# Channel projection phase: seven rotating PSUM banks for the unit products, and the token input loaded in eight separately signalled slices later in the group

A Trainium2 kernel in raw Bass, reviewed for correctness before it was run.

## The reference

~~~python
import jax
import jax.numpy as jnp
from jax import lax
import numpy as np
D_MODEL = 1024
BATCH = 1
SEQ = 2048
DEPTH = 1
D_MIX = D_MODEL
MLSTM_HEADS = 4
MLSTM_DH = (D_MIX // 2) // MLSTM_HEADS
MLSTM_W = MLSTM_HEADS * MLSTM_DH
GLA_HEADS = 4
GLA_DV = (D_MIX // 2) // GLA_HEADS
GLA_DK = GLA_DV // 2
GLA_WV = GLA_HEADS * GLA_DV
GLA_WK = GLA_HEADS * GLA_DK
GLA_GATE_RANK = 16
GLA_GATE_NORM = 16.0
CONV_WIDTH = 4
MLSTM_CHUNK = 128
GLA_CHUNK = 64
D_PROJ = 4 * MLSTM_W + 2 * MLSTM_HEADS + 2 * GLA_WK + 2 * GLA_WV + GLA_GATE_RANK
N_GROUPS = 4
EXPERTS_PER_GROUP = 8
N_EXPERTS = N_GROUPS * EXPERTS_PER_GROUP
TOP_K = 2
D_EXPERT = D_MODEL // 2
MOE_BLOCK = 256
EPS = 1e-6
kernel_name = 'hymba_mlstm_gla_hmoe'
def rmsnorm(x, g):
    xf = x.astype(jnp.float32)
    y = xf * lax.rsqrt(jnp.mean(xf * xf, axis=-1, keepdims=True) + EPS)
    return (y * g.astype(jnp.float32)).astype(x.dtype)
def head_rmsnorm(h):
    h = h * lax.rsqrt(jnp.mean(h * h, axis=-1, keepdims=True) + EPS)
    return h.reshape(h.shape[0], h.shape[1], -1)
def split_proj(p):
    sizes = [MLSTM_W, MLSTM_W, MLSTM_W, MLSTM_W, MLSTM_HEADS, MLSTM_HEADS,
             GLA_WK, GLA_WK, GLA_WV, GLA_WV, GLA_GATE_RANK]
    offs, acc = [], 0
    for s in sizes[:-1]:
        acc += s
        offs.append(acc)
    return jnp.split(p, offs, axis=-1)
def heads(t, n_heads):
    return t.reshape(t.shape[0], t.shape[1], n_heads, -1)
def to_chunks(t, L):
    B, S = t.shape[0], t.shape[1]
    t = t.reshape((B, S // L, L) + t.shape[2:])
    return jnp.swapaxes(jnp.moveaxis(t, 1, 0), 2, 3)
def from_chunks(y):
    y = jnp.moveaxis(jnp.swapaxes(y, 2, 3), 0, 1)
    B, NC, L = y.shape[0], y.shape[1], y.shape[2]
    return y.reshape((B, NC * L) + y.shape[3:])
def causal_dwconv(u, w, b):
    out = lax.conv_general_dilated(u, w[:, None, :], window_strides=(1,),
                                   padding=[(CONV_WIDTH - 1, 0)],
                                   dimension_numbers=('NWC', 'WIO', 'NWC'),
                                   feature_group_count=u.shape[-1])
    return out + b
def mlstm_chunked(q, k, v, ig, lf):
    B, S, H, dk = q.shape
    dv = v.shape[-1]
    L = MLSTM_CHUNK
    tri = jnp.tril(jnp.ones((L, L), dtype=bool))
    def body(carry, inp):
        C, n, m = carry
        qc, kc, vc, ic, fc = inp
        b = jnp.cumsum(fc, axis=-1)
        logD = jnp.where(tri, b[..., :, None] - b[..., None, :] + ic[..., None, :], -jnp.inf)
        m_inter = b + m[..., None]
        m_j = jnp.maximum(m_inter, jnp.max(logD, axis=-1))
        s = jnp.einsum('bhjd,bhsd->bhjs', qc, kc) * jnp.exp(logD - m_j[..., None])
        a = jnp.exp(m_inter - m_j)
        num = jnp.einsum('bhjs,bhsv->bhjv', s, vc) + a[..., None] * jnp.einsum('bhjd,bhdv->bhjv', qc, C)
        den = jnp.sum(s, axis=-1) + a * jnp.einsum('bhjd,bhd->bhj', qc, n)
        h = num / jnp.maximum(jnp.abs(den), jnp.exp(-m_j))[..., None]
        g = b[..., -1]
        logw = g[..., None] - b + ic
        m_new = jnp.maximum(g + m, jnp.max(logw, axis=-1))
        kw = kc * jnp.exp(logw - m_new[..., None])[..., None]
        decay = jnp.exp(g + m - m_new)
        C_new = decay[..., None, None] * C + jnp.einsum('bhsd,bhsv->bhdv', kw, vc)
        n_new = decay[..., None] * n + jnp.sum(kw, axis=2)
        return (C_new, n_new, m_new), h
    init = (jnp.zeros((B, H, dk, dv), jnp.float32), jnp.zeros((B, H, dk), jnp.float32),
            jnp.zeros((B, H), jnp.float32))
    xs = (to_chunks(q, L), to_chunks(k, L), to_chunks(v, L), to_chunks(ig, L), to_chunks(lf, L))
    _, hs = lax.scan(body, init, xs)
    return from_chunks(hs)
def gla_chunked(q, k, v, la):
    B, S, H, dk = q.shape
    dv = v.shape[-1]
    L = GLA_CHUNK
    tri = jnp.tril(jnp.ones((L, L), dtype=bool))[..., None]
    def body(Sst, inp):
        qc, kc, vc, ac = inp
        Bc = jnp.cumsum(ac, axis=2)
        diff = jnp.where(tri, Bc[:, :, :, None, :] - Bc[:, :, None, :, :], -jnp.inf)
        A = jnp.einsum('bhjc,bhsc,bhjsc->bhjs', qc, kc, jnp.exp(diff))
        o = jnp.einsum('bhjs,bhsv->bhjv', A, vc) + jnp.einsum('bhjc,bhcv->bhjv', qc * jnp.exp(Bc), Sst)
        gL = Bc[:, :, -1, :]
        kd = kc * jnp.exp(gL[:, :, None, :] - Bc)
        S_new = jnp.exp(gL)[..., None] * Sst + jnp.einsum('bhsc,bhsv->bhcv', kd, vc)
        return S_new, o
    init = jnp.zeros((B, H, dk, dv), jnp.float32)
    xs = (to_chunks(q, L), to_chunks(k, L), to_chunks(v, L), to_chunks(la, L))
    _, os_ = lax.scan(body, init, xs)
    return from_chunks(os_)
def parallel_mixer(xn, w_in, conv_w, conv_b, b_gate, w_gla_gate, b_gla_gate, head_norm, w_out):
    f32 = jnp.float32
    Bsz, S, _ = xn.shape
    p = xn @ w_in
    q_m, k_m, v_m, o_m, i_m, f_m, q_g, k_g, v_g, z_g, r_g = split_proj(p)
    qk = jax.nn.silu(causal_dwconv(jnp.concatenate([q_m, k_m], axis=-1), conv_w, conv_b))
    q_m, k_m = jnp.split(qk, 2, axis=-1)
    gates = jnp.concatenate([i_m, f_m], axis=-1).astype(f32) + b_gate.astype(f32)
    ig = gates[..., :MLSTM_HEADS]
    lf = jax.nn.log_sigmoid(gates[..., MLSTM_HEADS:])
    h_m = mlstm_chunked(heads(q_m, MLSTM_HEADS).astype(f32),
                        heads(k_m, MLSTM_HEADS).astype(f32) * (MLSTM_DH ** -0.5),
                        heads(v_m, MLSTM_HEADS).astype(f32), ig, lf)
    la = jax.nn.log_sigmoid((r_g @ w_gla_gate + b_gla_gate).astype(f32)) / GLA_GATE_NORM
    h_g = gla_chunked(heads(q_g, GLA_HEADS).astype(f32) * (GLA_DK ** -0.5),
                      heads(k_g, GLA_HEADS).astype(f32),
                      heads(v_g, GLA_HEADS).astype(f32), heads(la, GLA_HEADS))
    hc = jnp.concatenate([head_rmsnorm(h_m), head_rmsnorm(h_g)], axis=-1)
    gate_out = jnp.concatenate([jax.nn.sigmoid(o_m), jax.nn.silu(z_g)], axis=-1).astype(f32)
    y = hc * head_norm.astype(f32) * gate_out
    return y.astype(xn.dtype) @ w_out
def hier_moe(xn, w_group, b_group, w_expert, b_expert, w_gu, w_down):
    f32 = jnp.float32
    Bsz, S, D = xn.shape
    T = Bsz * S
    xt = xn.reshape(T, D)
    g_logit = (xt @ w_group).astype(f32) + b_group.astype(f32)
    g_prob = jax.nn.softmax(g_logit, axis=-1)
    g_sel = jnp.argmax(g_logit, axis=-1)
    g_gate = jnp.take_along_axis(g_prob, g_sel[:, None], axis=-1)
    e_logit = ((xt @ w_expert).astype(f32) + b_expert.astype(f32)).reshape(T, N_GROUPS, EXPERTS_PER_GROUP)
    e_logit = jnp.take_along_axis(e_logit, g_sel[:, None, None], axis=1)[:, 0]
    top_v, top_i = lax.top_k(e_logit, TOP_K)
    wts = jax.nn.softmax(top_v, axis=-1) * g_gate
    eid = (g_sel[:, None] * EXPERTS_PER_GROUP + top_i).reshape(-1).astype(jnp.int32)
    tid = jnp.repeat(jnp.arange(T, dtype=jnp.int32), TOP_K)
    wflat = wts.reshape(-1)
    order = jnp.argsort(eid)
    se, st, sw = eid[order], tid[order], wflat[order]
    counts = jnp.bincount(eid, length=N_EXPERTS).astype(jnp.int32)
    pcounts = (counts + MOE_BLOCK - 1) // MOE_BLOCK * MOE_BLOCK
    pend = jnp.cumsum(pcounts)
    pstart = pend - pcounts
    start = jnp.cumsum(counts) - counts
    n_assign = T * TOP_K
    pos = pstart[se] + jnp.arange(n_assign, dtype=jnp.int32) - start[se]
    n_blocks = (n_assign + MOE_BLOCK - 1) // MOE_BLOCK + N_EXPERTS
    tok_buf = jnp.full((n_blocks * MOE_BLOCK,), T, jnp.int32).at[pos].set(st)
    w_buf = jnp.zeros((n_blocks * MOE_BLOCK,), f32).at[pos].set(sw)
    blk_exp = jnp.minimum(jnp.searchsorted(pend, jnp.arange(n_blocks, dtype=jnp.int32) * MOE_BLOCK,
                                           side='right'), N_EXPERTS - 1)
    xt_pad = jnp.concatenate([xt, jnp.zeros((1, D), xt.dtype)], axis=0)
    def expert_block(args):
        tok, wb, e = args
        xb = xt_pad[tok]
        gate, up = jnp.split(xb @ w_gu[e], 2, axis=-1)
        yb = (jax.nn.silu(gate) * up) @ w_down[e]
        return yb.astype(f32) * wb[:, None]
    ys = lax.map(expert_block, (tok_buf.reshape(n_blocks, MOE_BLOCK),
                                w_buf.reshape(n_blocks, MOE_BLOCK), blk_exp))
    y = jax.ops.segment_sum(ys.reshape(-1, D), tok_buf, num_segments=T + 1)[:T]
    return y.astype(xn.dtype).reshape(Bsz, S, D)
def setup_inputs(seed: int = 0) -> dict:
    key = jax.random.key(seed)
    ks = jax.random.split(key, 20)
    f32 = jnp.float32
    nrm = lambda k, shape, scale: jax.random.normal(k, shape, f32) * scale
    x = jax.random.normal(ks[0], (BATCH, SEQ, D_MODEL), f32)
    norm_mix = 1.0 + nrm(ks[1], (DEPTH, D_MODEL), 0.02)
    w_in = nrm(ks[2], (DEPTH, D_MODEL, D_PROJ), D_MODEL ** -0.5)
    conv_w = nrm(ks[3], (DEPTH, CONV_WIDTH, 2 * MLSTM_W), CONV_WIDTH ** -0.5)
    conv_b = nrm(ks[4], (DEPTH, 2 * MLSTM_W), 0.02)
    i_bias = nrm(ks[5], (DEPTH, MLSTM_HEADS), 0.1)
    f_bias = jnp.linspace(3.0, 6.0, MLSTM_HEADS, dtype=f32)[None, :] + nrm(ks[6], (DEPTH, MLSTM_HEADS), 0.1)
    b_mlstm_gate = jnp.concatenate([i_bias, f_bias], axis=-1)
    w_gla_gate = nrm(ks[7], (DEPTH, GLA_GATE_RANK, GLA_WK), GLA_GATE_RANK ** -0.5)
    b_gla_gate = nrm(ks[8], (DEPTH, GLA_WK), 0.1)
    head_norm = 1.0 + nrm(ks[9], (DEPTH, D_MIX), 0.02)
    w_out = nrm(ks[10], (DEPTH, D_MIX, D_MODEL), D_MIX ** -0.5)
    norm_ffn = 1.0 + nrm(ks[11], (DEPTH, D_MODEL), 0.02)
    w_group = nrm(ks[12], (DEPTH, D_MODEL, N_GROUPS), D_MODEL ** -0.5)
    b_group = nrm(ks[13], (DEPTH, N_GROUPS), 0.01)
    w_expert = nrm(ks[14], (DEPTH, D_MODEL, N_EXPERTS), D_MODEL ** -0.5)
    b_expert = nrm(ks[15], (DEPTH, N_EXPERTS), 0.01)
    w_gu = nrm(ks[16], (DEPTH, N_EXPERTS, D_MODEL, 2 * D_EXPERT), D_MODEL ** -0.5)
    w_down = nrm(ks[17], (DEPTH, N_EXPERTS, D_EXPERT, D_MODEL), D_EXPERT ** -0.5)
    norm_final = 1.0 + nrm(ks[18], (D_MODEL,), 0.02)
    return {'x': x, 'norm_mix': norm_mix, 'w_in': w_in, 'conv_w': conv_w, 'conv_b': conv_b,
            'b_mlstm_gate': b_mlstm_gate, 'w_gla_gate': w_gla_gate, 'b_gla_gate': b_gla_gate,
            'head_norm': head_norm, 'w_out': w_out, 'norm_ffn': norm_ffn, 'w_group': w_group,
            'b_group': b_group, 'w_expert': w_expert, 'b_expert': b_expert, 'w_gu': w_gu,
            'w_down': w_down, 'norm_final': norm_final}
def reference(x, norm_mix, w_in, conv_w, conv_b, b_mlstm_gate, w_gla_gate, b_gla_gate,
              head_norm, w_out, norm_ffn, w_group, b_group, w_expert, b_expert, w_gu,
              w_down, norm_final):
    h = x
    for l in range(DEPTH):
        h = h + parallel_mixer(rmsnorm(h, norm_mix[l]), w_in[l], conv_w[l], conv_b[l],
                               b_mlstm_gate[l], w_gla_gate[l], b_gla_gate[l], head_norm[l], w_out[l])
        h = h + hier_moe(rmsnorm(h, norm_ffn[l]), w_group[l], b_group[l], w_expert[l],
                         b_expert[l], w_gu[l], w_down[l])
    return rmsnorm(h, norm_final)
_drawn_inputs = setup_inputs
def setup_inputs(seed=0):
    import zlib
    import numpy as np
    out = dict(_drawn_inputs(seed))
    spreads = {}
    factors = {'conv_b': 3.605,
     'head_norm': 2.688,
     'b_group': 22.474,
     'b_expert': 15.99,
     'norm_final': 8.417,
     'norm_ffn': 3.207}
    for name, (base, spread) in spreads.items():
        noise = np.random.default_rng([zlib.crc32(name.encode()), seed]).standard_normal(out[name].shape)
        drawn = base * np.exp(spread * noise) if base else spread * noise
        out[name] = jnp.asarray(drawn.astype(out[name].dtype))
    for name, factor in factors.items():
        out[name] = (out[name] * factor).astype(out[name].dtype)
    return out
~~~

## The kernel before

This version passed the check below.

Parts that the change does not touch are left out, as marked.

~~~python
import math
from contextlib import ExitStack
import concourse.bass as bass
from concourse import mybir
F32 = mybir.dt.float32
F32R = mybir.dt.float32r
I32 = mybir.dt.int32
U32 = mybir.dt.uint32
ALU = mybir.AluOpType
ACT = mybir.ActivationFunctionType
AX_X = mybir.AxisListType.X
P = 128
D = 1024
KC = D // P
T = 2048
NT = T // P
GRP = 512
NG = T // GRP
CPG = GRP // P
H = 4
DV = P
DK = 64
RANK = 16
CW = 4
W = H * DV
D_PROJ = 4 * W + 2 * H + 2 * H * DK + 2 * W + RANK
OFF_QK, OFF_VM, OFF_OM = 0, 2 * W, 3 * W
OFF_I = 4 * W
OFF_F = OFF_I + H
OFF_QKG = OFF_F + H
OFF_VG = OFF_QKG + 2 * H * DK
OFF_ZG = OFF_VG + W
OFF_R = OFF_ZG + W
NE, NGRP, EPG = 32, 4, 8
DE = 512
NBLK = 2 * T // P + NE
YB = NBLK + NT
EPS = 1e-6
SUB = 32
NSUB = P // SUB
VT_CAP = 1e30
NEG = -1e30
TABLES = "natural_log_exp_and_others"
LN_CAP = 2.0 ** 60
C_I, C_F, C_R, C_QKG, C_QK = 0, 32, 64, 80, 80 + 512
C_ALL = C_QK + 1024
def mm3(pe, out, ah, al, bh, bl, first, last):
    pe.matmul(out, ah, bh, start=first, stop=False)
    pe.matmul(out, ah, bl, start=False, stop=False)
# ... lines 50 to 52 left out
def constants(nc, sem, ctx, K):
    def sb(name, shape, dt=F32):
        return ctx.enter_context(nc.sbuf_tensor(name, shape, dt))
# ... lines 56 to 86 left out
def project_tokens(nc, sem, K, x, norm_mix, w_in, head_norm, S):
    ORDER = (OFF_OM, OFF_ZG, OFF_VM, OFF_VG)
    x_v = x.rearrange("b (t p) d -> (b t) p d", p=P)
    with ExitStack() as ctx:
        def sb(name, shape, dt=F32):
            return ctx.enter_context(nc.sbuf_tensor(name, shape, dt))
        def pb(name, shape):
            return ctx.enter_context(nc.psum_tensor(name, shape, F32))
        w_hi = sb("wt_hi", [P, 4, KC, W], F32R)
        w_lo = sb("wt_lo", [P, 4, KC, W], F32R)
        NSTAGE = 4
# ... lines 98 to 133 left out
        with nc.Block() as block:
# ... lines 135 to 146 left out
            def _(sp):
                sp.dma_start(x_in[:, 0, :], x_v[0]).then_inc(x_sem[0], 16)
                with nc.allow_non_contiguous_dma("norm weights by partition"):
                    sp.dma_start(g_mix[:, :], norm_mix.rearrange("l (c p) -> p (l c)", p=P)).then_inc(par_in, 16)
                sp.dma_start(hn[:, :], head_norm.to_broadcast((P, D))).then_inc(par_in, 16)
                sp.dma_start(x_in[:, 1, :], x_v[1]).then_inc(x_sem[1], 16)
                for n in range(4):
                    for k in range(KC):
                        i = n * KC + k
                        if i >= NSTAGE:
                            sp.wait_ge(w_split, i - NSTAGE + 1)
                        sp.dma_start(stage[:, i % NSTAGE, :],
                                     w_in[0, k * P:(k + 1) * P, ORDER[n]:ORDER[n] + W]
                                     ).then_inc(w_in_sem[i % NSTAGE], 16)
                sp.wait_ge(xg_ready, 1)
                sp.dma_start(S["xT"][:, :, 0:P].rearrange("c p t -> p c t"), xg[:, :, :]).then_inc(xT_out, 16)
                def step(t, u, has_next, i):
                    if has_next:
                        if isinstance(t, int) is False:
                            sp.dma_start(x_in[:, u, :], x_v[bass.ds(t + 2, 1)].rearrange("o p d -> (o p) d")
                                         ).then_inc(x_sem[u], 16)
                        sp.wait_ge(xg_ready, t + 2)
                        col = bass.ds(t * P + P, P)
                        sp.dma_start(S["xT"][:, :, col].rearrange("c p t -> p c t"), xg[:, :, :]).then_inc(xT_out, 16)
                    row = bass.ds(t, 1)
                    sp.wait_ge(gate_ready, t + 1)
# ... lines 173 to 180 left out
            def _(act):
                act.preload_act_table_set(TABLES)
                def norm(t, u, n_loaded):
# ... lines 184 to 187 left out
                    act.drain()
                    act.wait_ge(x_sem[u], n_loaded)
                    act.wait_ge(xposed, t)
                    act.activation(xn[:, :], x_in[:, u, :], ACT.Copy, scale=rstd[:, 0:1]).then_inc(xn_ready, 1)
                def hi(t, u):
                    act.wait_ge(xposed, t + 1)
# ... lines 194 to 200 left out
                for i in range(4 * KC):
                    n, k = divmod(i, KC)
                    act.wait_ge(w_in_sem[i % NSTAGE], 16 * (i // NSTAGE + 1))
                    act.activation(w_hi[:, n, k, :], stage[:, i % NSTAGE, :], ACT.Copy,
                                   scale=g_mix[:, k:k + 1]).then_inc(w_hid, 1)
                def step(t, u, has_next, i):
                    if has_next:
                        norm(t + 1, 1 - u, 16 * i + (16 if u == 0 else 32))
                    act.wait_ge(unit, 4 * t + 1)
                    act.wait_ge(gate_half, t)
                    act.activation(e_o[:, :], ps_u[0][:, :], ACT.Exp, scale=-1.0).then_inc(e_ready, 1)
                    act.wait_ge(unit, 4 * t + 2)
                    act.wait_ge(gate_ready, t)
                    act.activation(e_z[:, :], ps_u[1][:, :], ACT.Exp, scale=-1.0).then_inc(e_ready, 1)
                    for n, e in enumerate((e_o, e_z)):
                        act.wait_ge(e_capped, 2 * t + n + 1)
# ... lines 217 to 222 left out
                    act.wait_ge(unit, 4 * t + 3)
                    act.activation(val[:, 0:W], ps_u[2][:, :], ACT.Copy).then_inc(val_ready, 1)
                    act.wait_ge(unit, 4 * t + 4)
                    act.activation(val[:, W:D], ps_u[3][:, :], ACT.Copy).then_inc(val_ready, 1)
                over_tiles(act, step)
            @block.vector
            def _(dve):
                def squares(t, u, n_loaded):
                    dve.wait_ge(x_sem[u], n_loaded)
                    dve.wait_ge(xn_ready, t)
                    dve.tensor_tensor_reduce(sq[:, :], x_in[:, u, :], x_in[:, u, :], 1.0, 0.0, ALU.mult,
# ... lines 234 to 254 left out
                for i in range(4 * KC):
                    n, k = divmod(i, KC)
                    dve.wait_ge(w_hid, i + 1)
                    dve.scalar_tensor_tensor(out=w_lo[:, n, k, :], in0=stage[:, i % NSTAGE, :],
                                             scalar=g_mix[:, k:k + 1], in1=w_hi[:, n, k, :].bitcast(F32),
                                             op0=ALU.mult, op1=ALU.subtract).then_inc(w_split, 1)
                def step(t, u, has_next, i):
                    if has_next:
                        squares(t + 1, 1 - u, 16 * i + (16 if u == 0 else 32))
# ... lines 264 to 278 left out
            def _(pe):
                def xpose(t, u):
# ... lines 281 to 284 left out
                    last.then_inc(xposed, 1)
                def product(t, u, n):
                    pe.wait_ge(w_split, KC * (n + 1))
                    if n == 0:
                        pe.wait_ge(e_ready, 2 * t)
# ... lines 290 to 298 left out
                xpose(0, 0)
                def step(t, u, has_next, i):
                    product(t, u, 0)
                    product(t, u, 1)
# ... lines 303 to 307 left out
def project_channels(nc, sem, K, norm_mix, w_in, conv_w, conv_b, b_gate, w_gla, b_gla, S):
    NU = 13
    NV = 7
    NRES = 2 * NV + 8
    NCONV = 8
    with ExitStack() as ctx:
        def sb(name, shape, dt=F32):
            return ctx.enter_context(nc.sbuf_tensor(name, shape, dt))
        def pb(name, shape):
            return ctx.enter_context(nc.psum_tensor(name, shape, F32))
# ... lines 318 to 334 left out
        vt = th
        res = [sb(f"res{i}", [P, GRP]) for i in range(2)]
        keep_run = sb("keep_run", [P, GRP])
        max_run = sb("max_run", [H, GRP])
        IG, FG, BR, UR, CM, E1, E2, NM = [sb(f"row{i}", [H, GRP]) for i in range(8)]
        m_run = sb("m_run", [H, CPG + 1])
        dec = sb("dec", [H, CPG])
        rT = sb("rT", [RANK, GRP])
        la = sb("la", [P, GRP])
        ex = sb("ex", [P, GRP])
        Bc = sb("Bc", [P, GRP])
        gl = sb("gl", [P, CPG])
        ps_u = [pb(f"pc_u{i}", [P, GRP]) for i in range(4)]
        ps_la = pb("pc_la", [P, GRP])
        par = sem("tc_params")
        zeroed, made = sem("tc_zeroed"), sem("tc_masks")
        w_small_in = sem("tc_w_small")
        w_in_sem, w_hid, w_split = [sem(f"tc_w{i}") for i in range(4)], sem("tc_w_hi"), sem("tc_w_split")
        x_sem, x_hid, x_split = sem("tc_x"), sem("tc_x_hi"), sem("tc_x_split")
        unit, la_done = sem("tc_unit"), sem("tc_la")
        small_in, rT_ready = sem("tc_small"), sem("tc_rT")
        f_abs, f_log, row_args, row_exp = sem("tc_f_abs"), sem("tc_f_log"), sem("tc_row_args"), sem("tc_row_exp")
        z_ready, z_abs, z_log, b_ready = sem("tc_z"), sem("tc_z_abs"), sem("tc_z_log"), sem("tc_B")
        vt_ready, q_sub, gl_ready = sem("tc_vt"), sem("tc_q_sub"), sem("tc_gl")
        cin_ready, acc_ready, th_ready = sem("tc_cin"), sem("tc_acc"), sem("tc_tanh")
        res_ready, res_out = sem("tc_res"), [sem("tc_res_out0"), sem("tc_res_out1")]
        rows_out, gl_out = sem("tc_rows_out"), sem("tc_gl_out")
        def unit_cols(n):
            if n == 0:
                return 0, C_QKG
            if n <= 4:
# ... lines 366 to 373 left out
        W_TOP, W_GATES, W_PAIR, W_CONV = range(0, 5), (5,), ((6, 7), (8,)), range(9, NU)
# ... lines 375 to 379 left out
        with nc.Block() as block:
            @block.gpsimd
            def _(pool):
# ... lines 383 to 389 left out
                pool.memset(keep_run[:, 0:GRP:P], 0.0).then_inc(made, 1)
                pool.memset(max_run[:, 0:GRP:P], NEG).then_inc(made, 1)
                pool.wait_ge(x_split, KC)
                for n in range(1, NU):
                    if n > 4:
                        pool.wait_ge(w_split, n - 3)
                    c, m = unit_cols(n)
                    off = c - C_QK + OFF_QK if n > 4 else c - C_QKG + OFF_QKG
                    pool.dma_start(w_stage(n), w_in[0, :, off:off + m].rearrange("(k p) n -> p k n", p=P)
                                 ).then_inc(w_in_sem[(n - 1) % 4], 16)
            @block.sync
            def _(sp):
                def load_x(g):
                    sp.dma_start(stage[:, :, :], S["xT"][:, :, bass.ds(g * GRP, GRP)].rearrange("c p t -> p c t")
                                 ).then_inc(x_sem, 16)
                load_x(0)
                sp.wait_ge(made, 4)
                with nc.allow_non_contiguous_dma("parameters by channel"):
                    for c, off, n in ((C_I, OFF_I, H), (C_F, OFF_F, H), (C_R, OFF_R, RANK)):
                        sp.dma_start(stage_s[:, :, c:c + n], w_in[0, :, off:off + n].rearrange("(k p) n -> p k n", p=P)
                                     ).then_inc(w_small_in, 16)
                    for w in range(CW):
                        sp.dma_start(cw[:, w, :], conv_w[0, w].rearrange("(m p) -> p m", p=P)).then_inc(par, 16)
                    sp.dma_start(cb[:, :], conv_b.rearrange("l (m p) -> p (l m)", p=P)).then_inc(par, 16)
                    sp.dma_start(bi[:, :], b_gate[:, 0:H].rearrange("l h -> h l")).then_inc(par, 16)
                    sp.dma_start(bf[:, :], b_gate[:, H:2 * H].rearrange("l h -> h l")).then_inc(par, 16)
                    sp.dma_start(wg[:, :], w_gla[0]).then_inc(par, 16)
                    sp.dma_start(bg[:, :], b_gla.rearrange("l (c p) -> p (l c)", p=P)).then_inc(par, 16)
                def group(g, has_next):
                    tok = bass.ds(g * GRP, GRP)
                    def store(i, dst):
                        sp.wait_ge(res_ready, NRES * g + i + 1)
                        sp.dma_start(dst, res[i % 2][:, :]).then_inc(res_out[i % 2], 16)
                    for pair in range(2):
                        for v in range(5):
                            store(NV * pair + v, S["kR"][pair, v, :, tok])
                            if pair == 0 and v == 0:
                                sp.wait_ge(row_exp, 4 * (g + 1))
                                for q, ap in enumerate((UR, E1, E2, FG)):
                                    sp.dma_start(S["rows"][q, :, tok], ap[:, :]).then_inc(rows_out, 16)
                                sp.dma_start(S["nM"][:, tok], NM[:, :]).then_inc(rows_out, 16)
                                sp.dma_start(S["dec"][:, bass.ds(g * CPG, CPG)], dec[:, :]).then_inc(rows_out, 16)
                                if has_next and not isinstance(g, int):
                                    following = sp.snap(g + 1)
                                    sp.wait_ge(x_split, KC * g + KC)
                                    load_x(following)
                        sp.wait_ge(gl_ready, 2 * g + pair + 1)
                        sp.dma_start(S["gl"][pair, :, bass.ds(g * CPG, CPG)], gl[:, :]).then_inc(gl_out, 16)
                        for v in range(2):
                            store(NV * pair + 5 + v, S["qG"][pair, v, :, tok])
                    for m in range(NCONV):
                        store(2 * NV + m, S["qk"][m, :, tok])
                        if isinstance(g, int) and g == 0 and m == 2:
                            sp.wait_ge(w_split, NU)
                            load_x(1)
                group(0, True)
                with sp.Fori(1, NG - 1) as g:
                    group(g, True)
                group(NG - 1, False)
                for b in range(2):
                    sp.wait_ge(res_out[b], 16 * NG * NRES // 2)
                sp.wait_ge(rows_out, 16 * 6 * NG)
                sp.wait_ge(gl_out, 16 * 2 * NG)
            @block.tensor
            def _(pe):
                pe.wait_ge(par, 16 * 9)
                with pe.Fori(0, NG) as g:
                    def product(n, producer_free):
                        pe.wait_ge(w_split, n + 1)
                        for s, v in producer_free:
                            pe.wait_ge(s, v)
                        c, m = unit_cols(n)
                        for k in range(KC):
                            if n == 0:
                                pe.wait_ge(x_split, KC * g + k + 1)
                            last = mm3(pe, ps_u[n % 4][0:m, :], w_hi[:, k, c:c + m], w_lo[:, k, c:c + m],
                                       xT_hi[:, k, :], xT_lo[:, k, :], k == 0, k == KC - 1)
                        last.then_inc(unit, 1)
                    def gate(pair):
                        pe.wait_ge(rT_ready, g + 1)
                        pe.wait_ge(z_ready, 2 * g + pair)
                        pe.matmul(ps_la[:, :], wg[:, pair * P:(pair + 1) * P], rT[:, :],
                                  start=True, stop=True).then_inc(la_done, 1)
                    product(0, [(cin_ready, NCONV * g)])
                    product(1, [])
                    gate(0)
                    product(2, [])
                    gate(1)
                    product(3, [])
                    product(4, [(small_in, 2 * g + 2), (rT_ready, g + 1)])
                    product(5, [(res_ready, NRES * g + 5)])
                    product(6, [(res_ready, NRES * g + NV)])
                    product(7, [(res_ready, NRES * g + NV + 5)])
                    product(8, [(res_ready, NRES * g + 2 * NV)])
                    for n in range(9, NU):
                        product(n, [(cin_ready, NCONV * g + n - 8)])
            @block.scalar
            def _(act):
                act.preload_act_table_set(TABLES)
                act.wait_ge(par, 16 * 9)
                act.wait_ge(made, 6)
                def w_high(n):
                    if n == 0:
                        act.wait_ge(w_small_in, 48)
                    else:
                        act.wait_ge(w_in_sem[(n - 1) % 4], 16 * ((n - 1) // 4 + 1))
                    act.activation(w_unit(w_hi, n), w_stage(n), ACT.Copy).then_inc(w_hid, 1)
                def group(g, opening):
                    act.wait_ge(x_sem, 16 * g + 16)
                    if not opening:
                        act.wait_ge(unit, NU * g)
                    for k in range(KC):
                        act.activation(xT_hi[:, k, :], stage[:, k, :], ACT.Copy).then_inc(x_hid, 1)
                    if opening:
                        for n in W_TOP:
                            w_high(n)
                    act.preload_act_table_set(TABLES)
                    act.wait_ge(unit, NU * g + 1)
                    act.wait_ge(la_done, 2 * g)
                    act.activation(rT[:, :], ps_u[0][C_R:C_R + RANK, :], ACT.Copy).then_inc(rT_ready, 1)
                    act.wait_ge(rows_out, 96 * g)
                    act.activation(IG[:, :], ps_u[0][C_I:C_I + H, :], ACT.Copy).then_inc(small_in, 1)
                    act.activation(FG[:, :], ps_u[0][C_F:C_F + H, :], ACT.Copy).then_inc(small_in, 1)
                    act.wait_ge(f_abs, g + 1)
                    act.activation(E1[:, :], E1[:, :], ACT.Exp)
# ... lines 515 to 519 left out
                    for pair in range(2):
                        j = 2 * g + pair
                        act.wait_ge(la_done, j + 1)
                        act.wait_ge(b_ready, j)
                        act.activation(la[:, :], ps_la[:, :], ACT.Identity, bias=bg[:, pair:pair + 1]).then_inc(z_ready, 1)
                        act.wait_ge(z_abs, j + 1)
                        act.activation(ex[:, :], ex[:, :], ACT.Exp)
# ... lines 527 to 535 left out
                        for v in range(5):
                            i = NV * pair + v
                            if i >= 2:
                                act.wait_ge(res_ready, NRES * g + i - 1)
                            first = SUB * v + SUB // 2 - 1 if v < NSUB else P - 1
                            for c in range(CPG):
# ... lines 542 to 547 left out
                        i = NV * pair + 5
                        act.wait_ge(res_ready, NRES * g + i - 1)
                        act.activation(vt[i % 2][:, :], Bc[:, :], ACT.Exp).then_inc(vt_ready, 1)
                        i += 1
                        act.wait_ge(q_sub, j + 1)
                        act.activation(vt[i % 2][:, :], vt[i % 2][:, :], ACT.Exp).then_inc(vt_ready, 1)
                        if opening:
                            for n in W_PAIR[pair]:
                                w_high(n)
                    act.preload_act_table_set("exp_and_others")
                    def copy_in(m):
                        b = m % 2
                        act.wait_ge(unit, NU * g + 6 + m)
                        act.wait_ge(acc_ready, NCONV * g + m - 1) if m >= 2 else act.wait_ge(acc_ready, NCONV * g)
                        act.activation(cin[b][:, CW - 1:CW - 1 + GRP], ps_u[(5 + m) % 4][:, :], ACT.Copy).then_inc(cin_ready, 1)
                    def tanh(m):
                        act.wait_ge(acc_ready, NCONV * g + m + 1)
                        act.wait_ge(res_ready, NRES * g + 2 * NV + max(m - 1, 0))
                        act.activation(th[m % 2][:, :], acc[m % 2][:, :], ACT.Tanh).then_inc(th_ready, 1)
                    for m in range(NCONV):
                        if opening and m < len(W_CONV):
                            w_high(W_CONV[m])
                        copy_in(m)
                        if m:
                            tanh(m - 1)
                    tanh(NCONV - 1)
                group(0, True)
# ... lines 575 to 577 left out
            def _(dve):
# ... lines 579 to 583 left out
                def w_low(n):
                    dve.wait_ge(w_hid, n + 1)
                    dve.tensor_tensor(w_unit(w_lo, n), w_stage(n), w_unit(w_hi, n).bitcast(F32), ALU.subtract
                                      ).then_inc(w_split, 1)
                def group(g, opening):
                    for k in range(KC):
                        dve.wait_ge(x_hid, KC * g + k + 1)
                        dve.tensor_tensor(xT_lo[:, k, :], stage[:, k, :], xT_hi[:, k, :].bitcast(F32), ALU.subtract
                                          ).then_inc(x_split, 1)
                    if opening:
                        for n in W_TOP:
                            w_low(n)
                    dve.wait_ge(small_in, 2 * g + 2)
                    dve.tensor_scalar(IG[:, :], IG[:, :], bi[:, 0:1], None, ALU.add)
                    dve.tensor_scalar(FG[:, :], FG[:, :], bf[:, 0:1], None, ALU.add)
                    dve.drain()
                    neg_abs(dve, E1[:, :], FG[:, :]).then_inc(f_abs, 1)
                    def z_abs_step(pair):
                        dve.wait_ge(z_ready, 2 * g + pair + 1)
                        neg_abs(dve, ex[:, :], la[:, :]).then_inc(z_abs, 1)
                    z_abs_step(0)
# ... lines 605 to 629 left out
                    def result(i, producer, out_fn):
                        dve.wait_ge(res_out[i % 2], 8 * NRES * g + 16 * (i // 2))
                        dve.wait_ge(*producer)
                        out_fn(res[i % 2][:, :]).then_inc(res_ready, 1)
                    for pair in range(2):
                        j = 2 * g + pair
                        if pair:
                            z_abs_step(1)
                        dve.wait_ge(z_log, j + 1)
                        dve.scalar_tensor_tensor(out=la[:, :], in0=la[:, :], scalar=0.0, in1=ex[:, :],
                                                 op0=ALU.min, op1=ALU.subtract)
                        dve.drain()
                        dve.tensor_scalar(la[:, :], la[:, :], 1.0 / 16.0, None, ALU.mult)
                        dve.drain()
                        dve.tensor_tensor_scan(Bc[:, :], keep_run[:, :], la[:, :], 0.0, ALU.mult, ALU.add).then_inc(b_ready, 1)
                        kps, qps = ps_u[(1 + 2 * pair) % 4], ps_u[(2 + 2 * pair) % 4]
                        dve.wait_ge(unit, NU * g + 2 + 2 * pair)
                        for v in range(5):
                            i = NV * pair + v
                            result(i, (vt_ready, 2 * NV * g + i + 1), lambda o: dve.scalar_tensor_tensor(
                                out=o, in0=vt[i % 2][:, :], scalar=VT_CAP, in1=kps[:, :], op0=ALU.min, op1=ALU.mult))
                        i = NV * pair + 6
                        blocks = Bc[:, :].rearrange("p (b l) -> p b l", l=SUB)
                        ref = Bc[:, SUB // 2 - 1:GRP:SUB].rearrange("p (b o) -> p b o", o=1).to_broadcast((P, GRP // SUB, SUB))
                        dve.drain()
                        dve.wait_ge(unit, NU * g + 3 + 2 * pair)
                        dve.tensor_tensor(vt[i % 2][:, :].rearrange("p (b l) -> p b l", l=SUB), blocks, ref,
                                          ALU.subtract).then_inc(q_sub, 1)
# ... lines 658 to 664 left out
                    def conv(m):
                        b = m % 2
                        dve.wait_ge(cin_ready, NCONV * g + m + 1)
                        dve.tensor_copy(cin[b][:, 0:CW - 1], halo[:, m, :])
                        dve.drain()
# ... lines 670 to 691 left out
def recur(nc, sem, K, S):
    DA = DV + 1
    with ExitStack() as ctx:
        def sb(name, shape, dt=F32):
            return ctx.enter_context(nc.sbuf_tensor(name, shape, dt))
        def pb(name, shape):
            return ctx.enter_context(nc.psum_tensor(name, shape, F32))
# ... lines 699 to 710 left out
        U, A, EN, WC = 0, H, 2 * H, 3 * H
# ... lines 712 to 726 left out
        C = sb("r_C", [P, H, DA])
        G = sb("r_G", [P, 2, P])
# ... lines 729 to 740 left out
        N_, C_, KV_ = 0, 1, 2
# ... lines 742 to 744 left out
        NL = 8
# ... lines 746 to 757 left out
        with nc.Block() as block:
# ... lines 759 to 773 left out
            def _(sp):
# ... lines 775 to 778 left out
                def store(t, tile):
                    sp.wait_ge(y_ready, t + 1)
                    sp.dma_start(S["y"][bass.ds(tile, 1)].rearrange("o p d -> (o p) d"), y[:, :]).then_inc(y_out, 16)
                def step(t, u, waits):
                    first, tile = (sp.snap(t * P), sp.snap(t)) if waits else (t * P, t)
                    tok, row = bass.ds(first, P), bass.ds(tile, 1)
                    if waits:
# ... lines 786 to 861 left out
            def _(act):
# ... lines 863 to 869 left out
                def step(t, u, first):
                    act.wait_ge(turned, t + 1)
                    act.activation(cols[u][:, :], ps_cols, ACT.Copy).then_inc(cols_ready, 1)
                    act.drain()
                    act.wait_ge(arg_ready, t + 1)
# ... lines 875 to 884 left out
                    if not first:
                        act.wait_ge(gkv_done, t)
                    act.activation(kd[:, :, :], ps_kd, ACT.Copy).then_inc(kd_ready, 1)
                    if not first:
                        norm(t - 1)
# ... lines 890 to 895 left out
                    act.wait_ge(o_done, t + 1)
                    act.activation(o_g[u][:, :, :], ps_o, ACT.Copy).then_inc(o_copied, 1)
                step(0, 0, True)
                step(1, 1, False)
# ... lines 900 to 978 left out
def project_out_and_route(nc, sem, K, x, w_out, norm_ffn, w_group, b_group, w_expert, b_expert, S, R):
    x_v = x.rearrange("b (t p) d -> (b t) p d", p=P)
    NLG = NGRP + NE
    NS = (NBLK + 1) * P
    with ExitStack() as ctx:
        def sb(name, shape, dt=F32):
            return ctx.enter_context(nc.sbuf_tensor(name, shape, dt))
        def pb(name, shape):
            return ctx.enter_context(nc.psum_tensor(name, shape, F32))
# ... lines 988 to 1054 left out
        with nc.Block() as block:
# ... lines 1056 to 1071 left out
            def _(sp):
                sp.dma_start(y_in[0][:, :], S["y"][0]).then_inc(y_sem[0], 16)
                sp.dma_start(x_in[0][:, :], x_v[0]).then_inc(x_sem[0], 16)
                for k in range(KC):
                    if k >= 2:
                        sp.wait_ge(w_split, k - 1)
                    sp.dma_start(stage[:, k % 2, :], w_out[0, k * P:(k + 1) * P, :]).then_inc(w_in_sem[k % 2], 16)
                with nc.allow_non_contiguous_dma("small router weights"):
                    sp.dma_start(w_r[:, :, 0:NGRP], w_group.rearrange("l (c p) n -> p (l c) n", p=P)).then_inc(par, 16)
# ... lines 1081 to 1084 left out
                def step(t, u, first):
# ... lines 1086 to 1088 left out
                    if not (first and t == 0):
                        sp.dma_start(y_in[u][:, :], S["y"][bass.ds(tile, 1)].rearrange("o p d -> (o p) d")).then_inc(y_sem[u], 16)
                        if not first:
                            sp.wait_ge(h1_ready, t - 1)
                        sp.dma_start(x_in[u][:, :], x_v[bass.ds(tile, 1)].rearrange("o p d -> (o p) d")).then_inc(x_sem[u], 16)
                step(1, 1, True)
                with sp.Fori(1, NT // 2) as i:
# ... lines 1096 to 1098 left out
            def _(pe):
# ... lines 1100 to 1127 left out
                turn_y(0, 0, 16)
                pe.wait_ge(w_split, KC)
                pe.wait_ge(par, 80)
                turn_y(1, 1, 16)
                project(0, 0, 0)
                project(0, 0, 1)
                def step(t, u, i, has_next):
                    if has_next:
                        turn_y(t + 2, u, 16 * i + 32)
# ... lines 1137 to 1153 left out
            def _(act):
# ... lines 1155 to 1164 left out
                for k in range(KC):
                    act.wait_ge(w_in_sem[k % 2], 16 * (k // 2 + 1))
                    act.activation(w_hi[:, k, :], stage[:, k % 2, :], ACT.Copy).then_inc(w_hid, 1)
                hi(1, 1)
                def step(t, u, has_next):
                    if has_next:
                        hi(t + 2, u)
                    act.wait_ge(h1_ready, t + 1)
                    act.dma_start(S["h1"][bass.ds(t, 1)].rearrange("o p d -> (o p) d"), h1[u][:, :]).then_inc(h1_out[u], 16)
                    act.wait_ge(ssq_ready, t + 1)
                    act.activation(lnv[:, :], ssq[:, :], ACT.Ln, scale=1.0 / D, bias=K["eps"][:, :])
# ... lines 1176 to 1178 left out
                    act.wait_ge(xt_ready, t)
                    act.activation(sq[:, :], h1[u][:, :], ACT.Copy, scale=rstd[:, 0:1]).then_inc(scaled, 1)
                    act.wait_ge(xt_ready, t + 1)
                    act.dma_start(S["xt"][bass.ds(t * P, P), :], xt[u][:, :]).then_inc(xt_out[u], 16)
                    act.wait_ge(x_turned, t + 1)
                    act.wait_ge(lg_done, t)
                    act.activation(xtT[:, 0:4, :], ps_x[:, 0:4, :], ACT.Copy)
                    act.activation(xtT[:, 4:8, :], ps_x[:, 4:8, :], ACT.Copy).then_inc(xtT_ready, 1)
                with act.Fori(0, NT // 2 - 1) as i:
                    for u in range(2):
# ... lines 1189 to 1199 left out
            def _(dve):
# ... lines 1201 to 1207 left out
                for k in range(KC):
                    dve.wait_ge(w_hid, k + 1)
                    dve.tensor_tensor(w_lo[:, k, :], stage[:, k % 2, :], w_hi[:, k, :].bitcast(F32), ALU.subtract).then_inc(w_split, 1)
                lo(1, 1)
                dve.wait_ge(made, 4)
                dve.wait_ge(par, 80)
                def residual(t, u, i):
                    n_loaded = 16 * i + 16
                    dve.wait_ge(x_sem[u], n_loaded)
                    dve.wait_ge(out_done, t + 1)
                    if not (isinstance(i, int) and i == 0):
# ... lines 1219 to 1224 left out
                def logits(t):
                    dve.wait_ge(lg_done, t + 1)
                    dve.tensor_tensor(lg[:, bass.ds(t, 1), :].rearrange("p o n -> p (o n)"), ps_l[:, 0:NLG], b_r[:, :],
                                      ALU.add).then_inc(lg_ready, 1)
                def step(t, u, i, first, has_next):
                    residual(t, u, i)
                    dve.drain()
# ... lines 1232 to 1335 left out
def experts(nc, sem, K, w_gu, w_down, S, R):
    KD = DE // P
    NPC = KC + KD
# ... lines 1339 to 1341 left out
    PIECES = ([(slice(*k), gate_c) for k in gate_ks] + [(slice(*k), up_c) for k in up_ks]
              + [(slice(k, k + 1), all_c) for k in range(KC, NPC)])
    UP, DP, NP = len(gate_ks), len(gate_ks) + len(up_ks), len(PIECES)
    def piece_of(k, c):
        return next((i for i, (ks, cs) in enumerate(PIECES) if ks.start == k and cs == c), None)
    HE = DE // 2
    with ExitStack() as ctx:
        def sb(name, shape, dt=F32):
            return ctx.enter_context(nc.sbuf_tensor(name, shape, dt))
        def pb(name, shape):
            return ctx.enter_context(nc.psum_tensor(name, shape, F32))
# ... lines 1353 to 1389 left out
        with nc.Block() as block:
            @block.sync
            def _(sp):
                def load(e, waits):
                    ex = e if isinstance(e, int) else sp.snap(e)
                    row = bass.ds(ex, 1)
                    for i in range(NPC):
                        if waits:
                            last = UP + i // 2 if i < KC else DP + i - KC
                            sp.wait_ge(w_split, NP * e + (last + 1 - NP))
                        src = (w_gu[0, row, i * P:(i + 1) * P, :] if i < KC
                               else w_down[0, row, (i - KC) * P:(i - KC + 1) * P, :])
                        sp.dma_start(stage[:, i, :], src.rearrange("o p n -> (o p) n")).then_inc(w_in_sem[i], 16)
                load(0, False)
                with sp.Fori(1, NE) as e:
# ... lines 1405 to 1551 left out
def combine(nc, sem, K, norm_final, S, R, out):
    out_v = out.rearrange("b (t p) d -> (b t) p d", p=P)
    with ExitStack() as ctx:
        def sb(name, shape, dt=F32):
            return ctx.enter_context(nc.sbuf_tensor(name, shape, dt))
        NB = 2
# ... lines 1558 to 1629 left out
def program(nc, x, norm_mix, w_in, conv_w, conv_b, b_mlstm_gate, w_gla_gate, b_gla_gate,
            head_norm, w_out, norm_ffn, w_group, b_group, w_expert, b_expert, w_gu,
            w_down, norm_final, out):
    def scratch(name, shape, dt=F32):
        return nc.dram_tensor(name, shape, dt).ap()
    S = {
# ... lines 1636 to 1651 left out
    def phase(build, *args):
        own = []
        def sem(name):
            own.append(nc.alloc_semaphore(name=name))
# ... lines 1656 to 1659 left out
    with ExitStack() as ctx:
        K = {}
# ... lines 1662 to 1665 left out
        R = {
            "pos": ctx.enter_context(nc.sbuf_tensor("pos", [P, 2 * NT], I32)),
            "wt": ctx.enter_context(nc.sbuf_tensor("wt", [P, NT, 2], F32)),
            "nb": ctx.enter_context(nc.sbuf_tensor("nb", [P, NE], I32)),
            "first": ctx.enter_context(nc.sbuf_tensor("first", [P, NE], I32)),
            "incl": ctx.enter_context(nc.sbuf_tensor("incl_i", [P, NE], I32)),
# ... lines 1672 to 1675 left out
_INS = ["x", "norm_mix", "w_in", "conv_w", "conv_b", "b_mlstm_gate", "w_gla_gate", "b_gla_gate", "head_norm",
        "w_out", "norm_ffn", "w_group", "b_group", "w_expert", "b_expert", "w_gu", "w_down", "norm_final"]
def kernel(**inputs):
# ... lines 1679 to 1683 left out
    for name in _INS:
        a = np.ascontiguousarray(inputs[name])
        arrays[f"in_{name}_dram"] = a
        args.append(nc.dram_tensor(f"in_{name}_dram", a.shape, mybir.dt.from_np(a.dtype), kind="ExternalInput").ap())
    out = nc.dram_tensor("out_0_dram", (1, T, D), F32, kind="ExternalOutput").ap()
# ... lines 1689 to 1692 left out
~~~

## The change

The change lets the PE run further ahead of the engines that drain its products. Unit products rotate over seven PSUM banks instead of four, with the eighth left to the GLA gate, and each reuse wait is moved to the product that now reuses the bank. The next group's input is fetched in eight slices, each with its own semaphore, issued two at a time between the convolution stores. The ACT split can then start on the first slice that lands, and the loads no longer compete with the early stores of the group.

~~~diff
--- before.py
+++ after.py
@@ -343,15 +343,17 @@
         la = sb("la", [P, GRP])
         ex = sb("ex", [P, GRP])
         Bc = sb("Bc", [P, GRP])
         gl = sb("gl", [P, CPG])
-        ps_u = [pb(f"pc_u{i}", [P, GRP]) for i in range(4)]
+        NPU = 7
+        ps_u = [pb(f"pc_u{i}", [P, GRP]) for i in range(NPU)]
         ps_la = pb("pc_la", [P, GRP])
         par = sem("tc_params")
         zeroed, made = sem("tc_zeroed"), sem("tc_masks")
         w_small_in = sem("tc_w_small")
         w_in_sem, w_hid, w_split = [sem(f"tc_w{i}") for i in range(4)], sem("tc_w_hi"), sem("tc_w_split")
-        x_sem, x_hid, x_split = sem("tc_x"), sem("tc_x_hi"), sem("tc_x_split")
+        x_sem = [sem(f"tc_x{k}") for k in range(KC)]
+        x_hid, x_split = sem("tc_x_hi"), sem("tc_x_split")
         unit, la_done = sem("tc_unit"), sem("tc_la")
         small_in, rT_ready = sem("tc_small"), sem("tc_rT")
         f_abs, f_log, row_args, row_exp = sem("tc_f_abs"), sem("tc_f_log"), sem("tc_row_args"), sem("tc_row_exp")
         z_ready, z_abs, z_log, b_ready = sem("tc_z"), sem("tc_z_abs"), sem("tc_z_log"), sem("tc_B")
@@ -398,12 +400,12 @@
                     pool.dma_start(w_stage(n), w_in[0, :, off:off + m].rearrange("(k p) n -> p k n", p=P)
                                  ).then_inc(w_in_sem[(n - 1) % 4], 16)
             @block.sync
             def _(sp):
-                def load_x(g):
-                    sp.dma_start(stage[:, :, :], S["xT"][:, :, bass.ds(g * GRP, GRP)].rearrange("c p t -> p c t")
-                                 ).then_inc(x_sem, 16)
-                load_x(0)
+                def load_x(g, ks):
+                    for k in ks:
+                        sp.dma_start(stage[:, k, :], S["xT"][k, :, bass.ds(g * GRP, GRP)]).then_inc(x_sem[k], 16)
+                load_x(0, range(KC))
                 sp.wait_ge(made, 4)
                 with nc.allow_non_contiguous_dma("parameters by channel"):
                     for c, off, n in ((C_I, OFF_I, H), (C_F, OFF_F, H), (C_R, OFF_R, RANK)):
                         sp.dma_start(stage_s[:, :, c:c + n], w_in[0, :, off:off + n].rearrange("(k p) n -> p k n", p=P)
@@ -415,8 +417,9 @@
                     sp.dma_start(bf[:, :], b_gate[:, H:2 * H].rearrange("l h -> h l")).then_inc(par, 16)
                     sp.dma_start(wg[:, :], w_gla[0]).then_inc(par, 16)
                     sp.dma_start(bg[:, :], b_gla.rearrange("l (c p) -> p (l c)", p=P)).then_inc(par, 16)
                 def group(g, has_next):
+                    following = g + 1 if isinstance(g, int) else sp.snap(g + 1)
                     tok = bass.ds(g * GRP, GRP)
                     def store(i, dst):
                         sp.wait_ge(res_ready, NRES * g + i + 1)
                         sp.dma_start(dst, res[i % 2][:, :]).then_inc(res_out[i % 2], 16)
@@ -428,21 +431,19 @@
                                 for q, ap in enumerate((UR, E1, E2, FG)):
                                     sp.dma_start(S["rows"][q, :, tok], ap[:, :]).then_inc(rows_out, 16)
                                 sp.dma_start(S["nM"][:, tok], NM[:, :]).then_inc(rows_out, 16)
                                 sp.dma_start(S["dec"][:, bass.ds(g * CPG, CPG)], dec[:, :]).then_inc(rows_out, 16)
-                                if has_next and not isinstance(g, int):
-                                    following = sp.snap(g + 1)
-                                    sp.wait_ge(x_split, KC * g + KC)
-                                    load_x(following)
                         sp.wait_ge(gl_ready, 2 * g + pair + 1)
                         sp.dma_start(S["gl"][pair, :, bass.ds(g * CPG, CPG)], gl[:, :]).then_inc(gl_out, 16)
                         for v in range(2):
                             store(NV * pair + 5 + v, S["qG"][pair, v, :, tok])
                     for m in range(NCONV):
                         store(2 * NV + m, S["qk"][m, :, tok])
-                        if isinstance(g, int) and g == 0 and m == 2:
-                            sp.wait_ge(w_split, NU)
-                            load_x(1)
+                        if has_next and 2 <= m < 6:
+                            if m == 2:
+                                sp.wait_ge(w_split, NU)
+                                sp.wait_ge(x_split, KC * g + KC)
+                            load_x(following, (2 * m - 4, 2 * m - 3))
                 group(0, True)
                 with sp.Fori(1, NG - 1) as g:
                     group(g, True)
                 group(NG - 1, False)
@@ -461,9 +462,9 @@
                         c, m = unit_cols(n)
                         for k in range(KC):
                             if n == 0:
                                 pe.wait_ge(x_split, KC * g + k + 1)
-                            last = mm3(pe, ps_u[n % 4][0:m, :], w_hi[:, k, c:c + m], w_lo[:, k, c:c + m],
+                            last = mm3(pe, ps_u[n % NPU][0:m, :], w_hi[:, k, c:c + m], w_lo[:, k, c:c + m],
                                        xT_hi[:, k, :], xT_lo[:, k, :], k == 0, k == KC - 1)
                         last.then_inc(unit, 1)
                     def gate(pair):
                         pe.wait_ge(rT_ready, g + 1)
@@ -475,15 +476,16 @@
                     gate(0)
                     product(2, [])
                     gate(1)
                     product(3, [])
-                    product(4, [(small_in, 2 * g + 2), (rT_ready, g + 1)])
-                    product(5, [(res_ready, NRES * g + 5)])
-                    product(6, [(res_ready, NRES * g + NV)])
-                    product(7, [(res_ready, NRES * g + NV + 5)])
-                    product(8, [(res_ready, NRES * g + 2 * NV)])
-                    for n in range(9, NU):
-                        product(n, [(cin_ready, NCONV * g + n - 8)])
+                    for n in range(4, NPU):
+                        product(n, [])
+                    product(7, [(small_in, 2 * g + 2), (rT_ready, g + 1)])
+                    product(8, [(res_ready, NRES * g + 5)])
+                    product(9, [(res_ready, NRES * g + NV)])
+                    product(10, [(res_ready, NRES * g + NV + 5)])
+                    product(11, [(res_ready, NRES * g + 2 * NV)])
+                    product(12, [(cin_ready, NCONV * g + 1)])
             @block.scalar
             def _(act):
                 act.preload_act_table_set(TABLES)
                 act.wait_ge(par, 16 * 9)
@@ -494,12 +496,12 @@
                     else:
                         act.wait_ge(w_in_sem[(n - 1) % 4], 16 * ((n - 1) // 4 + 1))
                     act.activation(w_unit(w_hi, n), w_stage(n), ACT.Copy).then_inc(w_hid, 1)
                 def group(g, opening):
-                    act.wait_ge(x_sem, 16 * g + 16)
                     if not opening:
                         act.wait_ge(unit, NU * g)
                     for k in range(KC):
+                        act.wait_ge(x_sem[k], 16 * g + 16)
                         act.activation(xT_hi[:, k, :], stage[:, k, :], ACT.Copy).then_inc(x_hid, 1)
                     if opening:
                         for n in W_TOP:
                             w_high(n)
@@ -558,9 +560,9 @@
                     def copy_in(m):
                         b = m % 2
                         act.wait_ge(unit, NU * g + 6 + m)
                         act.wait_ge(acc_ready, NCONV * g + m - 1) if m >= 2 else act.wait_ge(acc_ready, NCONV * g)
-                        act.activation(cin[b][:, CW - 1:CW - 1 + GRP], ps_u[(5 + m) % 4][:, :], ACT.Copy).then_inc(cin_ready, 1)
+                        act.activation(cin[b][:, CW - 1:CW - 1 + GRP], ps_u[(5 + m) % NPU][:, :], ACT.Copy).then_inc(cin_ready, 1)
                     def tanh(m):
                         act.wait_ge(acc_ready, NCONV * g + m + 1)
                         act.wait_ge(res_ready, NRES * g + 2 * NV + max(m - 1, 0))
                         act.activation(th[m % 2][:, :], acc[m % 2][:, :], ACT.Tanh).then_inc(th_ready, 1)
@@ -641,9 +643,9 @@
                         dve.drain()
                         dve.tensor_scalar(la[:, :], la[:, :], 1.0 / 16.0, None, ALU.mult)
                         dve.drain()
                         dve.tensor_tensor_scan(Bc[:, :], keep_run[:, :], la[:, :], 0.0, ALU.mult, ALU.add).then_inc(b_ready, 1)
-                        kps, qps = ps_u[(1 + 2 * pair) % 4], ps_u[(2 + 2 * pair) % 4]
+                        kps, qps = ps_u[1 + 2 * pair], ps_u[2 + 2 * pair]
                         dve.wait_ge(unit, NU * g + 2 + 2 * pair)
                         for v in range(5):
                             i = NV * pair + v
                             result(i, (vt_ready, 2 * NV * g + i + 1), lambda o: dve.scalar_tensor_tensor(
~~~

## The check

The check is the build for the chip, then a run in the instruction-level simulator with its race detector on. The run must end, and the outputs must be finite and agree with the reference within bounds. The ways it can end:

A. it passes
B. a data race: two accesses to the same memory (SBUF, PSUM or DRAM) that nothing orders, a PSUM bank conflict among them
C. a semaphore race: a wait that different increments can meet, or an increment or clear that is not ordered with a wait and can change what the wait sees
D. deadlock or hang: instructions wait on each other for ever, whether the build finds the cycle, the simulator stops, or the run times out
E. NaN or inf turns up in an output or on the way
F. wrong values: finite, but they differ from the reference by more than the check allows
G. a read of memory that was never written or still holds another tile's data, or an access out of bounds
H. the build refuses the kernel: no space, an operand or instruction that the hardware rules do not allow, or a check of the builder such as low-precision accumulation
I. the chip stops the program with an error

## The review, before the run

**Bank reuse inside a group (highest risk).** Units 0..12 map through `n % NPU` to banks 0..6, then 0..5. Each reused bank needs its old reader finished:
- Unit 7 takes bank 0 from unit 0. The readers are the rT, IG and FG copies, covered by `(small_in, 2 * g + 2), (rT_ready, g + 1)`.
- Unit 8 takes bank 1 from unit 1 (`kps`, pair 0), whose five reads end at `NRES * g + 5`.
- Unit 9 takes bank 2 from unit 2 (`qps`, pair 0), finished at `NRES * g + NV`.
- Unit 10 takes bank 3 from unit 3, covered by `NRES * g + NV + 5`.
- Unit 11 takes bank 4 from unit 4, covered by `NRES * g + 2 * NV`.
- Unit 12 takes bank 5 from unit 5, which `copy_in(0)` reads. `cin_ready` at `NCONV * g + 1` is exactly that copy.

**Bank reuse across groups.** The last users of banks 0..6 are units 7, 8, 9, 10, 11, 12 and 6. All are convolution units drained by `copy_in`. `product(0, [(cin_ready, NCONV * g)])` waits for all eight copies of the previous group. Products 1..6 follow it in PE order, so their empty wait lists are sound.

**Reader indices.** `kps, qps = ps_u[1 + 2 * pair], ps_u[2 + 2 * pair]` gives 1, 2 and 3, 4. `copy_in` uses `(5 + m) % NPU`, matching the producer. The `unit` counts in these waits are unchanged, as is the order of products. ACT and DVE share banks 1..4 only in different generations, separated by a PE write.

**PSUM space.** Seven `[P, GRP]` fp32 tiles plus `ps_la` are eight tiles of 2 KiB, the entire 16 KiB per partition. The Trainium skill's page "PSUM — Partial Sum Buffer" gives eight such banks. The constants use an SBUF helper, and phase tiles live in their own `ExitStack`. One more PSUM tile in the omitted lines would overflow, but both PSUM allocations appear together here.

**Stage reuse.** `load_x(following, ...)` overwrites `stage`. In group 0 the weights pass through it too. At `m == 2` SP waits `w_split >= 13`, so every weight split has finished reading. It also waits `x_split >= KC * g + KC`, so DVE's split has finished, and ACT's through `x_hid`. Slices issued at m = 3, 4, 5 follow those waits in SP order. The ranges `(2 * m - 4, 2 * m - 3)` for m = 2..5 cover 0..7 once.

**Semaphore counts.** Each `x_sem[k]` gets 16 per group and ACT waits `16 * g + 16` before reading slice k. The next increment is issued only after that group's `x_split`, so two loads never share a count in flight. DVE is ordered behind ACT through `x_hid`.

**xT overwrite.** ACT still waits `unit >= NU * g` before rewriting `xT_hi`, and `xT_lo` follows through `x_hid`.

**Deadlock.** Every PE reuse wait is no stricter than before for the same unit. Both gates precede product 4, and pair 1 needs only units 3 and 4. Product 5 may stall on `w_split`, but DVE reaches that split without needing unit 5. In group 0 SP's `w_split` wait comes after store 16, as before, and is met by then. In later groups that count is already met, and no store of group g depends on x of group g + 1.

**Registers and bounds.** `following` is snapped at the top of the loop body, not midway, with the same value and the same address form. For the last group it is the integer 4 and is never used. `S["xT"][k, :, ...]` is `[P, GRP]`, matching `stage[:, k, :]`.

**Numerics.** Arithmetic and accumulation order are untouched.

**Least trusted place.** The shifted reuse waits of products 7..12, together with the omitted DVE lines, which must reach PSUM only through `kps` and `qps`.

A 0.90, B 0.03, C 0.01, D 0.02, E 0.005, F 0.01, G 0.005, H 0.02, I 0.00

Forecast: A

## The result

The version passed the check.

## Why

The run shows that this version passes. The reasons below come from reading the code. No run with a single wait removed is shown, so each slip named here is not run.

**Banks within a group.** Units 0 to 12 take banks 0 to 6 and then 0 to 5 through `ps_u[n % NPU]`. Each second user waits for the last reader of the first.
- Unit 7 in bank 0 waits for the gate copies: `(small_in, 2 * g + 2), (rT_ready, g + 1)`.
- Units 8 and 9 wait `NRES * g + 5` and `NRES * g + NV`, the ends of the `kps` and `qps` reads for pair 0.
- Units 10 and 11 wait `NRES * g + NV + 5` and `NRES * g + 2 * NV`, the same points for pair 1.
- Unit 12 in bank 5 waits `(cin_ready, NCONV * g + 1)`, the copy of unit 5.

These six conditions already stood in the old code, on units 4 to 9. Each marked the release of the same producing unit, 0 to 5. The change moves each one from the unit four later to the unit seven later.

In the groups after the first, dropping the wait of unit 12 would let PE write bank 5 with no visible wait ordering it after `copy_in(0)`. In group 0 the `w_split` wait of unit 12 would still order it, because ACT runs `w_high(12)` after `copy_in(0)`.

**Banks across groups.** The last users of banks 0 to 6 are units 7 to 12 and unit 6, all drained by `copy_in`. `product(0, [(cin_ready, NCONV * g)])` asks for all eight copies of every earlier group. Products 1 to 6 follow in PE order, so that line covers their empty lists. The same copies also lie behind the `x_split` wait of product 0: DVE raises that count for group g after ACT's slice copies of group g, which follow the eight `copy_in` calls of group g - 1 in ACT's order.

**Readers.** Both `copy_in`, with `ps_u[(5 + m) % NPU]`, and `kps, qps = ps_u[1 + 2 * pair], ps_u[2 + 2 * pair]` moved with the producer. A leftover `% 4` in `copy_in` would have read bank 1 for unit 5, which lies in bank 5.

**Space.** Seven unit tiles and `ps_la` fill the eight banks exactly. With `NPU = 8` there would be nine.

**Input slices.** SP overwrites `stage` only after `sp.wait_ge(w_split, NU)` and `sp.wait_ge(x_split, KC * g + KC)`. The first covers the staged weights. The second covers DVE's reads and, through `x_hid`, ACT's. `(2 * m - 4, 2 * m - 3)` for m = 2 to 5 issues slices 0 to 7 once each.

Each slice has its own `x_sem[k]`, which rises by 16 per group against `16 * g + 16`. One shared semaphore with stepped counts would have been unsafe. The Trainium skill's page "DMA: Bandwidth & Descriptors" says that the engines of one transfer finish independently, and that a later transfer's increments can fill an earlier one's count.

**Progress.** Each PE reuse wait is met no later than the old wait on the same unit. Most of the loads moved later in SP's order, but nothing SP waits for in group g needs the input of group g + 1.

**Not settled.** The left-out DVE lines hold the later `qps` uses, `w_low` for the late units and the end of `conv`. That they touch only the expected banks is inferred from the old waits and the pass. The gain in speed is not shown.

## On a chip

A pass in the simulator does not show that the deeper run-ahead of PE saves time on a chip, and no chip run is shown. The Trainium skill's page "PSUM — Partial Sum Buffer" says that two engines on one bank and quadrant at once raise an error and can corrupt data. By the visible code the semaphores keep them apart at any timing, but the left-out lines are covered here by the simulator run with its race detector, not by reading.

## The review in hindsight

The forecast was right. The deciding step was the full table of banks, both within a group and across groups: "The last users of banks 0..6 are units 7, 8, 9, 10, 11, 12 and 6." It showed that the single wait on product 0 protects seven banks, and so that the empty lists of products 1 to 6 are sound. The remark that each reuse wait is "no stricter than before for the same unit" carried most of the deadlock case.

One count is missing. The change adds seven semaphores, and the review did not compare the total with the 256 of the core. The visible lines of this phase allocate 43 against 36 before, so the gap was harmless for those lines.

The review could also have said that the six release conditions are the old ones moved from unit n to unit n + 3. That gives direct support from the earlier passing version, including for the left-out readers.

## What to carry to other kernels

When a rotation of buffers changes its length, list the users of each slot in order and check every reuse wait against the last reader of the previous user, both inside the trip and across the loop edge. Where a slot is reused with an empty wait list, look for another wait on the same engine, at that point or earlier, that covers that slot too. Change the index on the reading side together with the writing side, and count the banks. When one transfer is cut into several in flight and each piece is waited for separately, give each piece its own semaphore.
